# Second-layer attention: regrouping of the low-part, divide and output-split work over the key steps of each head, with query low parts computed in two halves

A Trainium2 kernel in raw Bass, reviewed for correctness before it was run.

## The reference

~~~python
import math
import jax, jax.numpy as jnp
from jax import lax
import numpy as np
D_MODEL = 1024
BATCH = 1
SEQ = 1024
DEPTH = 2
GRID_W = 64
CTX_LEN = 256
EPS = 1e-6
Q_BLOCK = 128
ROPE_THETA = 10000.0
F32 = jnp.float32
POOL_WINDOWS = (2, 4, 8, 16)
POOL_GROUP = D_MODEL // 8
POOL_WIDTH = POOL_GROUP * len(POOL_WINDOWS)
DIFF_HEADS = 4
DIFF_HEAD_DIM = 64
DIFF_V_DIM = 2 * DIFF_HEAD_DIM
DIFF_QK_WIDTH = DIFF_HEADS * 2 * DIFF_HEAD_DIM
DIFF_WIDTH = DIFF_HEADS * DIFF_V_DIM
AB_IN_WIDTH = POOL_WIDTH + 2 * DIFF_QK_WIDTH + DIFF_WIDTH
AB_OUT_WIDTH = POOL_WIDTH + DIFF_WIDTH
MLA_HEADS = 16
MLA_NOPE = 64
MLA_ROPE = 32
MLA_QK = MLA_NOPE + MLA_ROPE
MLA_V = 64
MLA_Q_RANK = 384
MLA_KV_RANK = 256
FFN_HIDDEN = -(-(8 * D_MODEL) // (3 * 256)) * 256
N_AB = (DEPTH + 1) // 2
N_MLA = DEPTH // 2
kernel_name = "hybrid_pool_diffattn_mla_prefix_dit"
def rmsnorm(x, g):
    xf = x.astype(F32)
    y = xf * lax.rsqrt(jnp.mean(xf * xf, axis=-1, keepdims=True) + EPS)
    return (y * g.astype(F32)).astype(x.dtype)
def adaln(cond, w, b):
    m = jax.nn.silu(cond) @ w + b
    return jnp.split(m, 6, axis=-1)
def modulate(h, shift, scale):
    return h * (1.0 + scale) + shift
def axial_rope(rows, rot_dim):
    n_freq = rot_dim // 4
    freqs = ROPE_THETA ** (-jnp.arange(n_freq, dtype=F32) / n_freq)
    row = jnp.repeat(jnp.arange(rows, dtype=F32), GRID_W)
    col = jnp.tile(jnp.arange(GRID_W, dtype=F32), rows)
    ang = jnp.concatenate([row[:, None] * freqs, col[:, None] * freqs], axis=-1)
    return jnp.cos(ang), jnp.sin(ang)
def apply_rope(x, cos, sin):
    shp = (cos.shape[0],) + (1,) * (x.ndim - 3) + (cos.shape[1],)
    cs, sn = cos.reshape(shp), sin.reshape(shp)
    xf = x.astype(F32)
    half = x.shape[-1] // 2
    x1, x2 = xf[..., :half], xf[..., half:]
    return jnp.concatenate([x1 * cs - x2 * sn, x1 * sn + x2 * cs], axis=-1).astype(x.dtype)
def sweep_query_blocks(core, q, *kv):
    b, n = q.shape[:2]
    nb = n // Q_BLOCK
    qb = jnp.moveaxis(q.reshape((b, nb, Q_BLOCK) + q.shape[2:]), 1, 0)
    o = lax.map(lambda qi: core(qi, *kv), qb)
    return jnp.moveaxis(o, 0, 1).reshape((b, n) + o.shape[3:])
def attn_core(q, k, v, scale):
    s = jnp.einsum('bqhd,bkhd->bhqk', q.astype(F32), k.astype(F32)) * scale
    p = jax.nn.softmax(s, axis=-1)
    return jnp.einsum('bhqk,bkhe->bqhe', p, v.astype(F32)).astype(v.dtype)
def diff_attn_core(q, k, v, lam, scale):
    s = jnp.einsum('bqhjd,bkhjd->bhjqk', q.astype(F32), k.astype(F32)) * scale
    p = jax.nn.softmax(s, axis=-1)
    pd = p[:, :, 0] - lam * p[:, :, 1]
    return jnp.einsum('bhqk,bkhe->bqhe', pd, v.astype(F32)).astype(v.dtype)
def multiscale_pool(u, pool_w, pool_scale):
    b, n, _ = u.shape
    uf = u.astype(F32)
    cs = jnp.concatenate([jnp.zeros((b, 1, POOL_WIDTH), F32), jnp.cumsum(uf, axis=1)], axis=1)
    t = jnp.arange(n)
    outs = []
    for g, w in enumerate(POOL_WINDOWS):
        lo = jnp.clip(t - w // 2, 0, n)
        hi = jnp.clip(t - w // 2 + w, 0, n)
        sl = slice(g * POOL_GROUP, (g + 1) * POOL_GROUP)
        csg = cs[:, :, sl]
        mean = (csg[:, hi] - csg[:, lo]) / (hi - lo).astype(F32)[None, :, None]
        outs.append(mean - uf[:, :, sl])
    d = jnp.stack(outs, axis=2)
    y = jnp.einsum('blgc,gce->blge', d, pool_w.astype(F32)).reshape(b, n, POOL_WIDTH)
    return (y * pool_scale.astype(F32)).astype(u.dtype)
def pool_diff_mixer(a_lat, a_ctx, w_in, w_out, pool_w, pool_scale, q_g, k_g,
                    lq1, lk1, lq2, lk2, subln_g, lam_init, cos, sin, need_ctx):
    def project(a):
        b, n, _ = a.shape
        p = a @ w_in
        u, q, k, v = jnp.split(p, [POOL_WIDTH, POOL_WIDTH + DIFF_QK_WIDTH,
                                   POOL_WIDTH + 2 * DIFF_QK_WIDTH], axis=-1)
        q = rmsnorm(q.reshape(b, n, DIFF_HEADS, 2, DIFF_HEAD_DIM), q_g)
        k = rmsnorm(k.reshape(b, n, DIFF_HEADS, 2, DIFF_HEAD_DIM), k_g)
        v = v.reshape(b, n, DIFF_HEADS, DIFF_V_DIM)
        return u, q, k, v
    lam = (jnp.exp(jnp.sum(lq1.astype(F32) * lk1.astype(F32)))
           - jnp.exp(jnp.sum(lq2.astype(F32) * lk2.astype(F32))) + lam_init)
    scale = DIFF_HEAD_DIM ** -0.5
    def finish(u, o):
        b, n, _ = u.shape
        o = rmsnorm(o, subln_g) * (1.0 - lam_init)
        mixed = jnp.concatenate([multiscale_pool(u, pool_w, pool_scale),
                                 o.reshape(b, n, DIFF_WIDTH).astype(u.dtype)], axis=-1)
        return mixed @ w_out
    u_l, q_l, k_l, v_l = project(a_lat)
    u_c, q_c, k_c, v_c = project(a_ctx)
    q_l = apply_rope(q_l, cos, sin)
    k_l = apply_rope(k_l, cos, sin)
    k_all = jnp.concatenate([k_c, k_l], axis=1)
    v_all = jnp.concatenate([v_c, v_l], axis=1)
    o_l = sweep_query_blocks(lambda qi, kk, vv: diff_attn_core(qi, kk, vv, lam, scale), q_l, k_all, v_all)
    out_l = finish(u_l, o_l)
    out_c = None
    if need_ctx:
        out_c = finish(u_c, diff_attn_core(q_c, k_c, v_c, lam, scale))
    return out_l, out_c
def mla_mixer(a_lat, a_ctx, w_dq, q_lat_g, w_uq, w_dkv, kv_lat_g, w_ukv,
              q_g, k_g, w_out, cos, sin, need_ctx):
    def keys_values(a):
        b, n, _ = a.shape
        ckv = a @ w_dkv
        c_kv = rmsnorm(ckv[..., :MLA_KV_RANK], kv_lat_g)
        k_rope = ckv[..., MLA_KV_RANK:]
        kvh = (c_kv @ w_ukv).reshape(b, n, MLA_HEADS, MLA_NOPE + MLA_V)
        k = jnp.concatenate([kvh[..., :MLA_NOPE],
                             jnp.broadcast_to(k_rope[:, :, None, :], (b, n, MLA_HEADS, MLA_ROPE))], axis=-1)
        return rmsnorm(k, k_g), kvh[..., MLA_NOPE:]
    def queries(a):
        b, n, _ = a.shape
        q = (rmsnorm(a @ w_dq, q_lat_g) @ w_uq).reshape(b, n, MLA_HEADS, MLA_QK)
        return rmsnorm(q, q_g)
    def rope_tail(t):
        return jnp.concatenate([t[..., :MLA_NOPE], apply_rope(t[..., MLA_NOPE:], cos, sin)], axis=-1)
    scale = MLA_QK ** -0.5
    k_l, v_l = keys_values(a_lat)
    k_c, v_c = keys_values(a_ctx)
    q_l = rope_tail(queries(a_lat))
    k_l = rope_tail(k_l)
    k_all = jnp.concatenate([k_c, k_l], axis=1)
    v_all = jnp.concatenate([v_c, v_l], axis=1)
    b, n, _ = a_lat.shape
    o_l = sweep_query_blocks(lambda qi, kk, vv: attn_core(qi, kk, vv, scale), q_l, k_all, v_all)
    out_l = o_l.reshape(b, n, MLA_HEADS * MLA_V) @ w_out
    out_c = None
    if need_ctx:
        o_c = attn_core(queries(a_ctx), k_c, v_c, scale)
        out_c = o_c.reshape(a_ctx.shape[0], a_ctx.shape[1], MLA_HEADS * MLA_V) @ w_out
    return out_l, out_c
def swiglu(a, wg, wu, wd):
    return (jax.nn.silu(a @ wg) * (a @ wu)) @ wd
def setup_inputs(seed: int = 0) -> dict:
    key = jax.random.key(seed)
    ks = iter(jax.random.split(key, 48))
    def nrm(shape, scale):
        return jax.random.normal(next(ks), shape, F32) * scale
    def gain(shape):
        return 1.0 + 0.1 * jax.random.normal(next(ks), shape, F32)
    D = D_MODEL
    return {
        "x": nrm((BATCH, SEQ, D), 1.0),
        "c": nrm((BATCH, D), 1.0),
        "ctx": nrm((BATCH, CTX_LEN, D), 1.0),
        "c_ctx": nrm((D,), 1.0),
        "mod_w": nrm((DEPTH, D, 6 * D), 0.5 * D ** -0.5),
        "mod_b": nrm((DEPTH, 6 * D), 0.02),
        "norm_mix_g": gain((DEPTH, D)),
        "norm_ffn_g": gain((DEPTH, D)),
        "ffn_w_gate": nrm((DEPTH, D, FFN_HIDDEN), D ** -0.5),
        "ffn_w_up": nrm((DEPTH, D, FFN_HIDDEN), D ** -0.5),
        "ffn_w_down": nrm((DEPTH, FFN_HIDDEN, D), FFN_HIDDEN ** -0.5),
        "ab_w_in": nrm((N_AB, D, AB_IN_WIDTH), D ** -0.5),
        "ab_w_out": nrm((N_AB, AB_OUT_WIDTH, D), AB_OUT_WIDTH ** -0.5),
        "pool_w": nrm((N_AB, len(POOL_WINDOWS), POOL_GROUP, POOL_GROUP), POOL_GROUP ** -0.5),
        "pool_scale": gain((N_AB, POOL_WIDTH)),
        "diff_q_norm_g": gain((N_AB, DIFF_HEAD_DIM)),
        "diff_k_norm_g": gain((N_AB, DIFF_HEAD_DIM)),
        "diff_lam_q1": nrm((N_AB, DIFF_HEAD_DIM), 0.1),
        "diff_lam_k1": nrm((N_AB, DIFF_HEAD_DIM), 0.1),
        "diff_lam_q2": nrm((N_AB, DIFF_HEAD_DIM), 0.1),
        "diff_lam_k2": nrm((N_AB, DIFF_HEAD_DIM), 0.1),
        "diff_subln_g": gain((N_AB, DIFF_V_DIM)),
        "mla_w_dq": nrm((N_MLA, D, MLA_Q_RANK), D ** -0.5),
        "mla_q_lat_g": gain((N_MLA, MLA_Q_RANK)),
        "mla_w_uq": nrm((N_MLA, MLA_Q_RANK, MLA_HEADS * MLA_QK), MLA_Q_RANK ** -0.5),
        "mla_w_dkv": nrm((N_MLA, D, MLA_KV_RANK + MLA_ROPE), D ** -0.5),
        "mla_kv_lat_g": gain((N_MLA, MLA_KV_RANK)),
        "mla_w_ukv": nrm((N_MLA, MLA_KV_RANK, MLA_HEADS * (MLA_NOPE + MLA_V)), MLA_KV_RANK ** -0.5),
        "mla_q_norm_g": gain((N_MLA, MLA_QK)),
        "mla_k_norm_g": gain((N_MLA, MLA_QK)),
        "mla_w_out": nrm((N_MLA, MLA_HEADS * MLA_V, D), (MLA_HEADS * MLA_V) ** -0.5),
    }
def reference(x, c, ctx, c_ctx, mod_w, mod_b, norm_mix_g, norm_ffn_g,
              ffn_w_gate, ffn_w_up, ffn_w_down,
              ab_w_in, ab_w_out, pool_w, pool_scale, diff_q_norm_g, diff_k_norm_g,
              diff_lam_q1, diff_lam_k1, diff_lam_q2, diff_lam_k2, diff_subln_g,
              mla_w_dq, mla_q_lat_g, mla_w_uq, mla_w_dkv, mla_kv_lat_g, mla_w_ukv,
              mla_q_norm_g, mla_k_norm_g, mla_w_out):
    n_lat = x.shape[1]
    rows = n_lat // GRID_W
    cos_d, sin_d = axial_rope(rows, DIFF_HEAD_DIM)
    cos_m, sin_m = axial_rope(rows, MLA_ROPE)
    h, hc = x, ctx
    for layer in range(DEPTH):
        last = layer == DEPTH - 1
        sh1, sc1, g1, sh2, sc2, g2 = adaln(c, mod_w[layer], mod_b[layer])
        csh1, csc1, cg1, csh2, csc2, cg2 = adaln(c_ctx, mod_w[layer], mod_b[layer])
        a_lat = modulate(rmsnorm(h, norm_mix_g[layer]), sh1[:, None], sc1[:, None])
        a_ctx = modulate(rmsnorm(hc, norm_mix_g[layer]), csh1, csc1)
        if layer % 2 == 0:
            i = layer // 2
            lam_init = 0.8 - 0.6 * math.exp(-0.3 * layer)
            m_lat, m_ctx = pool_diff_mixer(
                a_lat, a_ctx, ab_w_in[i], ab_w_out[i], pool_w[i], pool_scale[i],
                diff_q_norm_g[i], diff_k_norm_g[i], diff_lam_q1[i], diff_lam_k1[i],
                diff_lam_q2[i], diff_lam_k2[i], diff_subln_g[i], lam_init,
                cos_d, sin_d, not last)
        else:
            i = layer // 2
            m_lat, m_ctx = mla_mixer(
                a_lat, a_ctx, mla_w_dq[i], mla_q_lat_g[i], mla_w_uq[i], mla_w_dkv[i],
                mla_kv_lat_g[i], mla_w_ukv[i], mla_q_norm_g[i], mla_k_norm_g[i],
                mla_w_out[i], cos_m, sin_m, not last)
        h = h + g1[:, None] * m_lat
        f_lat = modulate(rmsnorm(h, norm_ffn_g[layer]), sh2[:, None], sc2[:, None])
        h = h + g2[:, None] * swiglu(f_lat, ffn_w_gate[layer], ffn_w_up[layer], ffn_w_down[layer])
        if not last:
            hc = hc + cg1 * m_ctx
            f_ctx = modulate(rmsnorm(hc, norm_ffn_g[layer]), csh2, csc2)
            hc = hc + cg2 * swiglu(f_ctx, ffn_w_gate[layer], ffn_w_up[layer], ffn_w_down[layer])
    return h
_drawn_inputs = setup_inputs
def setup_inputs(seed=0):
    import zlib
    import numpy as np
    out = dict(_drawn_inputs(seed))
    spreads = {}
    factors = {'ctx': 3.127,
     'pool_scale': 2.993,
     'diff_q_norm_g': 8.0,
     'diff_k_norm_g': 8.0,
     'diff_lam_q1': 8.0,
     'diff_lam_k1': 8.0,
     'diff_lam_q2': 8.0,
     'diff_lam_k2': 8.0,
     'diff_subln_g': 3.046,
     'mla_w_dq': 2.669,
     'mla_q_lat_g': 8.0,
     'mla_kv_lat_g': 7.003,
     'mla_q_norm_g': 8.0,
     'mla_k_norm_g': 8.0}
    for name, (base, spread) in spreads.items():
        noise = np.random.default_rng([zlib.crc32(name.encode()), seed]).standard_normal(out[name].shape)
        drawn = base * np.exp(spread * noise) if base else spread * noise
        out[name] = __import__('jax').numpy.asarray(drawn.astype(out[name].dtype))
    for name, factor in factors.items():
        out[name] = (out[name] * factor).astype(out[name].dtype)
    return out
~~~

## The kernel before

This version passed the check below.

Parts that the change does not touch are left out, as marked.

~~~python
from contextlib import ExitStack
import numpy as np
import concourse.bass as bass
from concourse import mybir
F32 = mybir.dt.float32
F32R = mybir.dt.float32r
ALU = mybir.AluOpType
ACT = mybir.ActivationFunctionType
AX = mybir.AxisListType
D = 1024
KT = D // 128
LAT, CTX = 1024, 256
T = LAT + CTX
DEPTH = 2
EPS = 1e-6
GRID_W = 64
HEADS0, HD0 = 4, 64
VD0 = 2 * HD0
HEADS1, NOPE, ROPE, VD1 = 16, 64, 32, 64
QK1 = NOPE + ROPE
Q_RANK, KV_RANK = 384, 256
HIDDEN = 2816
HT = HIDDEN // 128
WINDOWS = (2, 4, 8, 16)
PAD = 16
LAM_INIT = 0.8 - 0.6
BANK = 512
CHUNKS = ((0, 512), (512, 512), (1024, 256))
RANGES = ((0, LAT, 0), (LAT, T, 1))
TT = T // 128
QT = LAT // 128
VEC = {}
# ... lines 33 to 40 left out
NVEC = _vec_columns()
# ... lines 42 to 55 left out
RING = 3
AHEAD, NQ1 = 8, HEADS1 * QK1
class Env:
# ... lines 59 to 61 left out
    def sbuf(self, ctx):
        return lambda name, shape, dt: ctx.enter_context(self.nc.sbuf_tensor(name, shape, dt))
    def phase(self, ctx):
        for h in self.clearing:
            self.nc.release_semaphore(h)
        self.clearing, self.live = self.live, []
        def sem(name):
            self.live.append(self.nc.alloc_semaphore(name=name))
# ... lines 70 to 112 left out
def attention0(e, qs, ks, vs, P, p1, pt, o_sb, sq, tmp, ahi, alo, pooled, mixp, w_out):
    nc, S = e.nc, e.scratch
    N, PT, RING_P = 10 * HEADS0, 6, 6
    PAIR_COUNT, PERIODS = 5 * HEADS0, 10 * HEADS0 + 12
    first_unit = [sum(len(PAIRS0[y % 5]) for y in range(J)) for J in range(PAIR_COUNT + 1)]
    with ExitStack() as ctx:
# ... lines 119 to 138 left out
        def pair_of(u):
            J = max(y for y in range(PAIR_COUNT) if first_unit[y] <= u)
            return J, u - first_unit[J]
        def work_in(n):
            if n % 2:
                J = (n - 3) // 2
                a = [("u", unit(J - 1, 4))]
                b = [("v", unit(J - 1, 3)), ("u", unit(J, 0)), ("v", unit(J - 1, 4)), ("u", unit(J, 1))]
            else:
                J = (n - 4) // 2
# ... lines 149 to 151 left out
        SUMS_AT = [10 * h + 17 for h in range(HEADS0 - 1)] + [N + 2]
        SCALES_AT = [[min(10 * h + x, N + 1) for x in (19, 20, 21, 22, 23)] for h in range(HEADS0 - 1)] + [[N + 3] * 5]
# ... lines 154 to 164 left out
        def tbank(x):
            return TB + turn_index[x] % 2 * BANK
        def tiles(h, p):
            return 2 * p, 2 * p + 1
        with nc.Block() as block:
            @block.sync
            def _(sp):
# ... lines 172 to 181 left out
                for h in range(1, HEADS0):
                    if h >= 2:
                        sp.wait_ge(s["ctx"], 10 * (h - 1))
                    load_keys0(e, sp, ks[h % 2], h, s[f"qk{h % 2}"])
                    load_queries0(e, sp, qs[h % 2], h, s[f"qk{h % 2}"])
                    values(h)
                for y in range(4):
# ... lines 189 to 200 left out
            def _(pe):
# ... lines 202 to 209 left out
                def context(n):
# ... lines 211 to 216 left out
                    for m in range(2):
                        for x in range(2):
                            last = nc.tensor.matmul(e.ps[:, CB + m * CTX:CB + (m + 1) * CTX], qs[h % 2][:, m, q * 128:(q + 1) * 128],
                                                    ks[h % 2][:, m, x, LAT:T], start=x == 0, stop=x == 1)
                    last.then_inc(s["ctx"], 1)
                def latent(n, m):
# ... lines 223 to 225 left out
                    for a in (0, BANK):
                        for x in range(2):
                            last = nc.tensor.matmul(e.ps[:, (M0, M1)[m] + a:(M0, M1)[m] + a + BANK],
                                                    qs[h % 2][:, m, q * 128:(q + 1) * 128], ks[h % 2][:, m, x, a:a + BANK],
                                                    start=x == 0, stop=x == 1)
                    last.then_inc(s[f"lat{m}"], 1)
# ... lines 232 to 265 left out
                def extra(x):
# ... lines 267 to 273 left out
                    else:
                        _, h, p = x
                        pe.wait_ge(s["rd"], h + 1)
                        for y, q in enumerate(tiles(h, p)):
                            last = nc.tensor.transpose(e.ps[:, tbank(x) + y * 128:tbank(x) + (y + 1) * 128],
                                                       rd[:, q:q + 1].broadcast_to([128, 128]), e.ident[:])
# ... lines 280 to 476 left out
POOL_SEGS = ((PAD, 0, LAT), (3 * PAD + LAT, LAT, CTX))
POOL_W = LAT + CTX + 4 * PAD
POOL_PADS = ((0, PAD), (PAD + LAT, 3 * PAD + LAT), (POOL_W - PAD, POOL_W))
# ... lines 480 to 482 left out
def pool_mixer(e, ahi, alo, residual, x_dram, pooled, parts, weights):
    nc = e.nc
    W, G = POOL_W, len(WINDOWS)
# ... lines 486 to 579 left out
def heads1(e, cqh, cql, ckh, ckl, krt, ssb, spare):
    nc, S = e.nc, e.scratch
    KQ, KK = Q_RANK // 128, KV_RANK // 128
    NQ = HEADS1 * QK1
    OUTS, VOUTS = 8, 4
# ... lines 585 to 598 left out
    with ExitStack() as ctx:
# ... lines 600 to 613 left out
        s = {x: sem("h1_" + x) for x in (
            "cons", "whi", "wlo", "tab", "pre", "sw", "rc", "prep", "unitq", "unitk", "unitv", "sqq", "sqk", "ssq", "ssk",
            "sdq", "sdk", "rq", "rk", "rkr", "qs", "ks", "ra", "qrot", "kr", "turn", "out0", "out1", "vout")}
        wfull = [sem(f"h1_wfull{x}") for x in range(7)]
        stored = [sem(f"h1_stored{x}") for x in range(OUTS)]
        vstored = [sem(f"h1_vstored{x}") for x in range(VOUTS)]
        QB, KB, VBANK, TB = 0, 3 * BANK, (5 * BANK, 2 * BANK), 6 * BANK
        WORDER = (("q", 0), ("k", 0), ("q", 1), ("k", 1), ("q", 2), ("k", 2), ("k", 3))
# ... lines 622 to 630 left out
        TURNS = 8 * 9
# ... lines 632 to 638 left out
        WIDE, LAST = 8 * QT - 20, TURNS - 8
# ... lines 640 to 656 left out
        with nc.Block() as block:
# ... lines 658 to 699 left out
            def _(pool):
# ... lines 701 to 715 left out
                def rope_q(t):
                    x = qn[:, t % 4, :].rearrange("p (h d) -> p h d", d=QK1)
                    pool.wait_ge(s["qs"], 2 * t + 2)
                    if t:
                        pool.wait_ge(s["qrot"], t)
# ... lines 721 to 740 left out
            def _(pe):
# ... lines 742 to 744 left out
                def query(t, n):
                    if t == 0:
                        pe.wait_ge(s["wlo"], split_at("q", n) + KQ - 1)
                    elif n == 0:
                        pe.wait_ge(s["qs"], 2 * t)
                    if t and n == 2:
                        pe.wait_ge(s["vout"], 2 * t)
# ... lines 752 to 762 left out
                def value(t, n):
# ... lines 764 to 767 left out
                    if n == 1 and t:
                        pe.wait_ge(s["qs"], 2 * t + 1 if t < QT else 2 * QT)
                        if t >= QT:
                            pe.wait_ge(s["vout"], 2 * t)
                    at = value_bank(t, n)
                    project(e.ps[:, at:at + BANK], t, ckh, ckl, wkh, wkl, 2 + n, KK).then_inc(s["unitv"], 1)
                def turn(t, u):
# ... lines 775 to 779 left out
                    if n % 8 == 0:
                        pe.wait_ge(s["qrot" if which == "q" else "kr"], 2 * g + 2)
                        pe.wait_ge(s["qs" if which == "q" else "ks"], 4 * g + 4 if which == "q" else 2 * g + 2)
                    if turn_before(n) is not None:
                        pe.wait_ge(s[f"out{turn_before(n) % 2}"], turn_before(n) // 2 + 1)
                    if n >= WIDE:
                        pe.wait_ge(s["qs"], 2 * QT)
                    bank = turn_bank(n)
                    for x in range(2):
# ... lines 789 to 907 left out
            def _(dve):
# ... lines 909 to 941 left out
                def scale_q(t, half):
                    if half == 1:
                        dve.wait_ge(s["sdq"], t + 1)
                        if t:
                            dve.wait_ge(s["qs"], 2 * t)
                        nc.vector.reciprocal(rq, sdq).then_inc(s["rq"], 1)
                        dve.wait_ge(s["rq"], t + 1)
# ... lines 949 to 951 left out
                    nc.vector.tensor_tensor(qn[:, t % 4, cols].rearrange("p (h d) -> p h d", d=QK1),
                                            e.ps[:, QB + cols.start:QB + cols.stop].rearrange("p (h d) -> p h d", d=QK1),
                                            rq[:, 8 * half:8 * half + 8].rearrange("p (h o) -> p h o", o=1)
                                            .broadcast_to([128, HEADS1 // 2, QK1]), ALU.mult).then_inc(s["qs"], 1)
                def scale_k(t):
                    dve.wait_ge(s["sdk"], t + 1)
# ... lines 958 to 1023 left out
def attention1(e, oh, ol, residual, mixp, w_out, ring_at):
    nc, S = e.nc, e.scratch
    with ExitStack() as ctx:
        sb, sem = e.phase(ctx)
        ks = nc.alloc_sbuf_tensor_at("a1_k", [128, 2, 2, T], F32R, offset=ring_at)
        qs = nc.alloc_sbuf_tensor_at("a1_q", [128, 2, 2, LAT], F32R, offset=ring_at + 16 * T)
        vs = sb("a1_v", [128, 2, TT, 3 * VD1], F32R)
        p = sb("a1_p", [128, 2, LAT], F32)
# ... lines 1032 to 1036 left out
        assert nc.sbuf_base <= e.stage_at
        s = {x: sem("a1_" + x) for x in ("begun", "unit", "zero", "qkhi", "qkact", "qklo", "vhi", "vlo", "v0", "v1", "rows", "aux", "auxr", "neg", "st", "exp", "pl",
                                         "pv", "raw", "sums", "cols", "row", "rec", "last", "whole", "ohi", "out", "x")}
        OB, XB = 4 * BANK, 6 * BANK
        KS, MAXES = TT, 20
        AUX = MAXES + 2
        UNITS = {0: range(0, 3), 1: range(3, 5), 2: range(5, 8), 3: range(8, 11), 4: range(11, 14), 5: range(14, 16), 6: range(16, 18),
                 7: range(18, 20), 8: range(20, 22)}
        def whole_keys(a, b):
            return e.stage[0:QK1, a:b]
        def whole_values(par):
            return vs[:, par, :, 2 * VD1:3 * VD1].bitcast(F32)
        def high_values(par):
            return vs[:, par, :, 0:VD1]
        def low_values(par):
            return vs[:, par, :, 2 * VD1:3 * VD1]
        def whole_queries(a, b):
            return e.stage[0:QK1, T + a:T + b]
        def unit(u):
            return (u // 2, u % 2) if u < 16 else (2 * (u - 16), 2)
        def walk(eng, step):
            def head(h, par, tiles, more=True):
                for kk in range(KS):
                    step(h, par, tiles, kk, more)
            head(0, 0, (0, None))
            with each(eng, HEADS1 // 2 - 1) as i:
                head(i * 2 + 1, 1, (i, i))
                head(i * 2 + 2, 0, (i + 1, i))
            head(HEADS1 - 1, 1, (HEADS1 // 2 - 1,) * 2, False)
        with nc.Block() as block:
            @block.sync
            def _(sp):
                free_at_start(sp, [(s["auxr"], 2), (s["exp"], 8), (s["pv"], 2), (s["raw"], 1),
                                   (s["whole"], 1), (s["ohi"], 1), (s["out"], 1), (s["neg"], 1)])
                sp.sem_inc(s["begun"], 1)
                def keys_and_queries(h):
                    sp.wait_ge(s["qklo"], h * 2)
                    load_stage(e, sp, h)
                def values(h, par, first=False):
                    if not first:
                        sp.wait_ge(s["pv"], h * KS - KS + 2)
                    sp.dma_start(whole_values(par), S["v1"][:, :, bass.ds(h * VD1, VD1)].rearrange("t p v -> p t v")).then_inc(s[f"v{par}"], 16)
                def reciprocals(g):
                    sp.wait_ge(s["raw"], g + 2)
                    sp.dma_start(sums[:, :], raw[64:65, :].rearrange("o (p x) -> o p x", p=128)).then_inc(s["sums"], 16)
                    sp.wait_ge(s["cols"], g + 1)
                    sp.dma_start(S["sum"].rearrange("o (p x) -> (o p) x", p=128), cols[:, :]).then_inc(s["row"], 16)
                    sp.wait_ge(s["row"], g * 16 + 16)
                    sp.wait_ge(s["whole"], g + 1)
                    sp.dma_start(rec[:, :], S["sum"].broadcast_to([64, LAT])).then_inc(s["rec"], 16)
                for x, n in (*e.vstored, *e.stored):
                    sp.wait_ge(x, n)
                values(0, 0, True)
                values(1, 1, True)
                keys_and_queries(1)
                for k in range(KT):
                    sp.dma_start(residual[:, k, :], S["h"][k, :, :]).then_inc(s["x"], 16)
                with each(sp, HEADS1 // 2 - 1) as i:
                    keys_and_queries(i * 2 + 2)
                    values(i * 2 + 2, 0)
                    reciprocals(i * 2)
                    keys_and_queries(i * 2 + 3)
                    values(i * 2 + 3, 1)
                    reciprocals(i * 2 + 1)
                reciprocals(HEADS1 - 2)
                sp.wait_ge(s["st"], 2 * KS * HEADS1)
                for N in range(RING):
# ... lines 1104 to 1107 left out
            def _(pe):
                def aux(g, par, u, first=False):
# ... lines 1110 to 1112 left out
                    if u == 0:
                        pe.wait_ge(s["qkhi"], g * 2 + 2)
                    if u == 8:
                        pe.wait_ge(s["qkact"], g * 2 + 1)
                    if u == 16:
                        pe.wait_ge(s["qkact"], g * 2 + 2)
                    if u == MAXES:
                        pe.wait_ge(s["neg"], g + 2)
                        if first:
                            pe.wait_ge(s["unit"], 1)
                    if not first:
                        pe.wait_ge(s["auxr"], g * AUX + u + 1)
                    elif u >= 4:
                        pe.wait_ge(s["auxr"], u - 1)
                    if u >= MAXES:
                        for x in range(4):
                            q = (u - MAXES) * 4 + x
                            last = nc.tensor.matmul(e.ps[:, bank + x * 128:bank + (x + 1) * 128],
                                                    neg[:, q:q + 1].broadcast_to([128, 128]), ident[:], start=True, stop=True)
                    elif u < 16:
                        q, c = unit(u)
                        last = nc.tensor.matmul(e.ps[:, bank:bank + BANK], qs[0:QK1, par, 0, q * 128:(q + 1) * 128],
                                                ks[0:QK1, par, 0, c * BANK:(c + 1) * BANK], start=True, stop=True)
                    else:
                        for x in range(2):
                            q = unit(u)[0] + x
                            last = nc.tensor.matmul(e.ps[:, bank + x * CTX:bank + (x + 1) * CTX],
                                                    qs[0:QK1, par, 0, q * 128:(q + 1) * 128],
                                                    ks[0:QK1, par, 0, LAT:T], start=True, stop=True)
                    last.then_inc(s["aux"], 1)
                def scores(h, par, kk, x):
                    k, a = h * KS + kk, x * BANK
                    if kk == 0 and x == 0:
                        pe.wait_ge(s["auxr"], h * AUX + AUX + 2)
                        pe.wait_ge(s["qklo"], h * 2 + 2)
                    kh_, kl_ = (ks[0:QK1 + 1, par, x, kk * 128:(kk + 1) * 128] for x in range(2))
                    qh_, ql_ = (qs[0:QK1 + 1, par, y, a:a + BANK] for y in range(2))
                    pe.wait_ge(s["exp"], k * 4 + 2 * x + 2)
                    o = (kk % 2) * 2 * BANK + a
                    products(nc, e.ps[:, o:o + BANK], [(kh_, kl_, qh_, ql_)]).then_inc(s["st"], 1)
                def value(h, par, kk, x):
                    k, a = h * KS + kk, x * BANK
                    if kk == 0 and x == 0:
                        pe.wait_ge(s["vlo"], h + 1)
                        pe.wait_ge(s["raw"], h + 1)
                    vone, vl = vs[:, par, kk, 0:2 * VD1], vs[:, par, kk, 2 * VD1:3 * VD1]
                    pe.wait_ge(s["pl"], k * 2 + x + 1)
                    h_, l_ = ph[:, kk % 2, a:a + BANK], pl[:, kk % 2, a:a + BANK]
                    o = OB + a
                    nc.tensor.matmul(e.ps[:, o:o + BANK], vone, h_, start=kk == 0, stop=False)
                    nc.tensor.matmul(e.ps[0:VD1, o:o + BANK], vl, h_, start=False, stop=False)
                    last = nc.tensor.matmul(e.ps[:, o:o + BANK], vone, l_, start=False, stop=kk == KS - 1)
                    if x == 1:
                        last.then_inc(s["pv"], 1)
                def step(h, par, tiles, kk, more):
                    units = list(UNITS.get(kk, ())) if more else []
                    for x in range(2):
                        if kk < KS - 1:
                            scores(h, par, kk + 1, x)
                        elif more:
                            scores(h + 1, 1 - par, 0, x)
                        for u in units[x:x + 1]:
                            aux(h + 1, 1 - par, u)
                    value(h, par, kk, 0)
                    for u in units[2:]:
# ... lines 1178 to 1194 left out
                return buf[64 * par:64 * par + 64, bass.ds(tile, 1), 0:LAT].rearrange("p o t -> p (o t)")
            @block.vector
            def _(dve):
                def read_aux(g, par, u, first=False):
                    bank = (XB, XB + BANK, OB, OB + BANK)[u % 4] if first else XB + (u % 2) * BANK
                    dve.wait_ge(s["aux"], g * AUX + u + 1)
                    if u >= MAXES:
                        x = u - MAXES
                        nc.vector.tensor_copy(qs[QK1:QK1 + 1, par, 0, x * BANK:(x + 1) * BANK],
                                              e.ps[QK1:QK1 + 1, bank:bank + BANK]).then_inc(s["auxr"], 1)
                        return
                    q, c = unit(u)
                    if u < 16:
                        nc.vector.tensor_reduce(top[:, q:q + 1, c], e.ps[:, bank:bank + BANK], AX.X, ALU.max).then_inc(s["auxr"], 1)
                    else:
                        nc.vector.tensor_reduce(top[:, q:q + 2, c], e.ps[:, bank:bank + BANK].rearrange("p (q k) -> p q k", k=CTX),
                                                AX.X, ALU.max).then_inc(s["auxr"], 1)
                    if u == MAXES - 1:
                        dve.wait_ge(s["auxr"], g * AUX + MAXES + 2)
                        nc.vector.tensor_reduce(neg[:, :], top[:, :, :], AX.X, ALU.max, negate=True).then_inc(s["neg"], 1)
                def step(h, par, tiles, kk, more):
                    if more and kk == 0:
                        high_parts(h, h + 1, 1 - par)
                    if more:
                        for u in UNITS.get(kk, ()):
                            if u == 0:
                                dve.wait_ge(s["neg"], h + 2)
                            read_aux(h + 1, 1 - par, u)
                    if tiles[1] is not None and kk == 1:
                        recip(h - 1)
                    if more and kk == 3:
                        queries_low(h + 1, 1 - par)
                    if more and kk == 4:
                        keys_low(h + 1, 1 - par)
                    if tiles[1] is not None and kk == 5:
                        dve.wait_ge(s["rec"], h * 16)
                        divide(h - 1, 1 - par)
                    if more and kk == 7:
                        values_low(h + 1, 1 - par)
                    if tiles[1] is not None and kk == 8:
                        low(h - 1, 1 - par, tiles[1])
                def values_low(g, par):
                    dve.wait_ge(s["vhi"], g + 1)
                    nc.vector.tensor_tensor(low_values(par), whole_values(par), high_values(par).bitcast(F32), ALU.subtract)\
                      .then_inc(s["vlo"], 1)
                def high_parts(h, g, par):
                    if not isinstance(h, int) or h:
                        dve.wait_ge(s["st"], h * 2 * KS)
                    dve.wait_ge(e.stage_k, g * 16 + 16)
                    nc.vector.tensor_copy(ks[0:QK1, par, 0, 0:LAT], whole_keys(0, LAT)).then_inc(s["qkhi"], 1)
                    dve.wait_ge(e.stage_q, g * 16 + 16)
                    nc.vector.tensor_copy(qs[0:QK1, par, 0, 0:BANK], whole_queries(0, BANK)).then_inc(s["qkhi"], 1)
                def keys_low(g, par):
                    dve.wait_ge(s["qkhi"], g * 2 + 2)
                    dve.wait_ge(s["qkact"], g * 2 + 2)
                    nc.vector.tensor_tensor(ks[0:QK1, par, 1, :], whole_keys(0, T), ks[0:QK1, par, 0, :].bitcast(F32),
                                            ALU.subtract).then_inc(s["qklo"], 1)
                def queries_low(g, par):
                    dve.wait_ge(s["qkhi"], g * 2 + 2)
                    dve.wait_ge(s["qkact"], g * 2 + 1)
                    nc.vector.tensor_tensor(qs[0:QK1, par, 1, :], whole_queries(0, LAT), qs[0:QK1, par, 0, :].bitcast(F32),
                                            ALU.subtract).then_inc(s["qklo"], 1)
                def recip(g):
                    dve.wait_ge(s["sums"], g * 16 + 16)
                    nc.vector.reciprocal(cols[:, :], sums[:, :]).then_inc(s["cols"], 1)
                def recip_last(g, x):
                    if x == 0:
                        dve.wait_ge(s["raw"], g + 2)
                        dve.wait_ge(s["whole"], g + 1)
                    nc.vector.reciprocal(rec[:, x * 128:(x + 1) * 128], raw[64:128, x * 128:(x + 1) * 128]).then_inc(s["last"], 1)
                def divide(g, par):
                    dve.wait_ge(s["out"], g + 1)
                    nc.vector.tensor_tensor(whole[64 * par:64 * par + 64, :], raw[0:64, :], rec[:, :],
                                            ALU.mult).then_inc(s["whole"], 1)
                def low(g, par, tile):
                    dve.wait_ge(s["ohi"], g + 2)
                    nc.vector.tensor_tensor(place(ol, par, tile), whole[64 * par:64 * par + 64, :],
                                            place(oh, par, tile).bitcast(F32), ALU.subtract).then_inc(s["out"], 1)
                nc.vector.tensor_copy(ident[:], e.ident[:]).then_inc(s["unit"], 1)
                for u in range(AUX):
                    read_aux(0, 0, u, True)
                walk(dve, step)
                for x in range(QT):
                    recip_last(HEADS1 - 1, x)
                dve.wait_ge(s["last"], QT)
                divide(HEADS1 - 1, 1)
                low(HEADS1 - 1, 1, HEADS1 // 2 - 1)
                dve.wait_ge(s["out"], HEADS1 + 1)
            @block.scalar
            def _(act):
                def step(h, par, tiles, kk, more):
                    k = h * KS + kk
                    for x in range(2):
                        act.wait_ge(s["st"], k * 2 + x + 1)
                        if x == 0:
                            act.wait_ge(s["pv"], k + 1)
                        c = slice(x * BANK, (x + 1) * BANK)
                        b = e.ps[:, (kk % 2) * 2 * BANK + x * BANK:(kk % 2) * 2 * BANK + (x + 1) * BANK]
                        nc.scalar.activation(ph[:, kk % 2, c], b, ACT.Exp).then_inc(s["exp"], 1)
                        nc.scalar.activation(p[:, kk % 2, c], b, ACT.Exp).then_inc(s["exp"], 1)
                    if more and kk == 1:
                        queries_high(h + 1, 1 - par)
                    if more and kk == 2:
                        keys_high(h + 1, 1 - par)
                    if more and kk == 5:
                        values_high(h + 1, 1 - par)
                    if kk == 0 and tiles[1] is not None:
                        copy_out(h - 1)
                    if kk == 8 and tiles[1] is not None:
                        high(h - 1, 1 - par, tiles[1])
                def queries_high(g, par):
                    act.wait_ge(e.stage_q, g * 16 + 16)
                    nc.scalar.activation(qs[0:QK1, par, 0, BANK:LAT], whole_queries(BANK, LAT), ACT.Copy).then_inc(s["qkact"], 1)
                def keys_high(g, par):
                    act.wait_ge(e.stage_k, g * 16 + 16)
                    nc.scalar.activation(ks[0:QK1, par, 0, LAT:T], whole_keys(LAT, T), ACT.Copy).then_inc(s["qkact"], 1)
                def values_high(g, par):
                    act.wait_ge(s[f"v{par}"], (g - par) * 8 + 16)
                    nc.scalar.activation(high_values(par), whole_values(par), ACT.Copy).then_inc(s["vhi"], 1)
                def copy_out(g):
                    act.wait_ge(s["pv"], g * KS + KS + 2)
                    act.wait_ge(s["whole"], g + 1)
                    nc.scalar.activation(raw[:, :], e.ps[:, OB:OB + LAT], ACT.Copy).then_inc(s["raw"], 1)
                def high(g, par, tile):
                    act.wait_ge(s["whole"], g + 2)
                    nc.scalar.activation(place(oh, par, tile), whole[64 * par:64 * par + 64, :], ACT.Copy).then_inc(s["ohi"], 1)
                for x, n in e.vstored:
                    act.wait_ge(x, n)
                act.wait_ge(e.stage_k, 16)
                nc.scalar.activation(ks[0:QK1, 0, 0, 0:LAT], whole_keys(0, LAT), ACT.Copy).then_inc(s["qkhi"], 1)
                act.wait_ge(e.stage_q, 16)
                nc.scalar.activation(qs[0:QK1, 0, 0, 0:BANK], whole_queries(0, BANK), ACT.Copy).then_inc(s["qkhi"], 1)
                queries_high(0, 0)
                keys_high(0, 0)
                values_high(0, 0)
                walk(act, step)
                copy_out(HEADS1 - 1)
                high(HEADS1 - 1, 1, HEADS1 // 2 - 1)
            @block.gpsimd
            def _(pool):
                def step(h, par, tiles, kk, more):
                    k = h * KS + kk
                    for x in range(2):
                        pool.wait_ge(s["exp"], k * 4 + 2 * x + 2 + 8)
                        c = slice(x * BANK, (x + 1) * BANK)
                        nc.gpsimd.tensor_tensor(pl[:, kk % 2, c], p[:, kk % 2, c], ph[:, kk % 2, c].bitcast(F32),
                                                ALU.subtract).then_inc(s["pl"], 1)
                for x, n in e.stored:
                    pool.wait_ge(x, n)
                zeros = p[:].rearrange("p x t -> p (x t)")[QK1:QK1 + 1, :]
                nc.gpsimd.memset(zeros, 0.0).then_inc(s["zero"], 1)
                pool.wait_ge(s["zero"], 1)
                def rows(par):
                    for dst, one in ((ks[QK1:QK1 + 1, par, 0, :], 1.0), (ks[QK1:QK1 + 1, par, 1, :], 0.0), (qs[QK1:QK1 + 1, par, 1, :], 0.0)):
                        nc.gpsimd.tensor_scalar(dst, zeros[:, 0:dst.shape[1]], one, 1.0, ALU.add, ALU.mult).then_inc(s["rows"], 1)
                    pool.wait_ge(s["rows"], 4 * par + 3)
                    nc.gpsimd.tensor_scalar(vs[:, par, :, VD1:2 * VD1], e.sel[:, 2:2 + VD1].rearrange("p (o v) -> p o v", o=1)
                                            .broadcast_to([128, TT, VD1]), 1.0, 1.0, ALU.mult, ALU.mult).then_inc(s["rows"], 1)
                    pool.wait_ge(s["rows"], 4 * par + 4)
                pool.wait_ge(s["qkhi"], 2)
                pool.wait_ge(s["qkact"], 2)
                for whole, hi, lo in ((whole_keys(0, T), ks[0:QK1, 0, 0, :], ks[0:QK1, 0, 1, :]),
                                      (whole_queries(0, LAT), qs[0:QK1, 0, 0, :], qs[0:QK1, 0, 1, :])):
                    nc.gpsimd.tensor_tensor(lo, whole, hi.bitcast(F32), ALU.subtract).then_inc(s["qklo"], 1)
                rows(0)
                pool.wait_ge(s["vhi"], 1)
                nc.gpsimd.tensor_tensor(low_values(0), whole_values(0), high_values(0).bitcast(F32), ALU.subtract).then_inc(s["vlo"], 1)
                pool.wait_ge(s["vlo"], 1)
                rows(1)
                walk(pool, step)
                for N in range(RING):
                    split_block(e, pool, mixp, 0, N, 1024)
def krb_sq(krt, sq):
    return sq[:, 0:TT * ROPE].rearrange("p (t f) -> p t f", f=ROPE)
def partial(nc, out, pairs, k0, k1):
    n = len(pairs)
    for k in range(k0, k1):
        sh, sl, mh, ml = pairs[k]
        for x, (a, b) in enumerate(((sh, mh), (sh, ml), (sl, mh))):
            last = nc.tensor.matmul(out, a, b, start=k == 0 and x == 0, stop=k == n - 1 and x == 2)
    return last
def mixer_ffn(e, name, stream, h, hi, lo, n_tok, w_out, w_ffn, layer, hidden, latents=None, out=None, mixp=None, split=0):
    nc = e.nc
    chunks = [c for c in CHUNKS if c[0] < n_tok]
    n = len(chunks)
    pairs = HT // 2
    which = 2 * layer + 1
    sg, hm, hh, hl = hidden
    slots = lambda at, count: [(at + x) % 3 for x in range(count)]
    ahead = RING if mixp else 0
    mixp = mixp or Piece(stream, slots(0, 2 * KT), 1)
    first = Piece(stream, slots(16, 4), 1)
    mid = Piece(stream, slots(20, 6), pairs - 1)
# ... lines 1388 to 1391 left out
    NJ, NA = len(jobs), KT
    UNITS = n * KT
    ST = 7 * BANK
    KV, KR, Q0 = 2, 2, 3
    with ExitStack() as ctx:
# ... lines 1397 to 1400 left out
        ROWS = 1 if latents else 2
# ... lines 1402 to 1431 left out
        if latents:
# ... lines 1433 to 1442 left out
            TB = 6 * BANK
        else:
            stored = sem(f"{name}_stored")
            GATE, DOWN, UP = (0, 1, 2, 3, 6, 7, 8), (4, 5, 9, 10), tuple(range(11, 18))
            HALVES, PRODUCTS = 18, 14
            QUARTERS = (0, 0), (1, 1), (1, 0), (0, 1)
# ... lines 1449 to 1488 left out
        NB = len(uses)
# ... lines 1490 to 1498 left out
        with nc.Block() as block:
# ... lines 1500 to 1562 left out
            def _(pool):
# ... lines 1564 to 1630 left out
                def downs(i, old, j, at, p=mid):
                    arrived(i, j, p)
                    settle(HALVES + j)
                    for c in range(2):
                        half(i, old, at[c], weight_half(j, c, p))
                def iteration(i, old, *more):
                    pair(i, old, 0, GATE, 0, (*more, lambda: downs(i, old, 2, DOWN[:2])))
                    downs(i, old, 3, DOWN[2:])
                    pair(i, old, 4, UP, 4, ())
# ... lines 1640 to 2340 left out
def layer0_rest(e, stream, h, hi, lo, w_out, w_ffn, latents, mixp, slots_at, hi_at, gated, split):
    nc, name, layer = e.nc, "l0", 0
    CTX_CHUNK, LATENT = CHUNKS[2], CHUNKS[:2]
# ... lines 2344 to 2355 left out
    CB = 6 * pairs
    passes = [(2, 0), (1,)]
    jobs = [(P, m, c) for P, cs in enumerate(passes) for m in range(KT) for c in cs]
    NJ, NA = len(jobs), 2 * KT
    NB = 2 * KT
    ST = 7 * BANK
    KV, KR, Q0 = 2, 2, 3
    OWN, BOTH, ROWS = 24, 24, 48
    IN_MIX, SHARED = 14, 32
    UNITS = 3 * KT
    GATE, DOWN, UP = (0, 1, 2, 3, 6, 7, 8), (4, 5, 9, 10), tuple(range(11, 18))
    HALVES, PRODUCTS = 18, 14
    QUARTERS = (0, 0), (1, 1), (1, 0), (0, 1)
    pbank = [x % 6 * BANK for x in range(PRODUCTS)]
    with ExitStack() as ctx:
# ... lines 2371 to 2417 left out
        TB = 6 * BANK
# ... lines 2419 to 3468 left out
def front(e, hi, lo, x, qs, ks):
    nc, S = e.nc, e.scratch
    V, K, Q, U = V0, K0, Q0_, U0
    PEMODS, FIRST, MODS, LATER, RAW = 8, 8, 16, 24, 2
    H = HEADS0
    with ExitStack() as ctx:
# ... lines 3475 to 3489 left out
        FOUTS = 5
# ... lines 3491 to 3510 left out
        MB, ST = 5 * BANK, 7 * BANK
        SPREAD = (6 * BANK, 5 * BANK, 6 * BANK)
        UNITS = 3 * KT
# ... lines 3514 to 3551 left out
        with nc.Block() as block:
            @block.sync
            def _(sp):
# ... lines 3555 to 3606 left out
                for i, (p, t) in enumerate(SEQ0):
# ... lines 3608 to 3624 left out
                    if (p, t) == (U, 9):
                        sp.wait_ge(s["vdone"], 2 * (FIRST + LATER))
                        landed(ordinal["t", 18] + 1)
                        for m in range(2):
                            load_queries0(e, sp, qs, 0, e.pre_q[m], (m,))
                    if p == K and t == 9:
                        sp.wait_ge(s["rot"], QT)
# ... lines 3632 to 4105 left out
def program(nc, dram, out):
# ... lines 4107 to 4109 left out
    with top:
        sb = e.sbuf(top)
        def sem(name):
            return top.enter_context(nc.semaphore(name))
        e.scratch = {n: nc.dram_tensor("scratch_" + n, shape, dt, kind="Internal").ap() for n, shape, dt in (
# ... lines 4115 to 4118 left out
        e.ps = top.enter_context(nc.psum_tensor("ps", [128, 8 * BANK], F32))
# ... lines 4120 to 4142 left out
        with nc.Block() as block:
# ... lines 4144 to 4147 left out
            def _(pe):
                pe.sem_inc(e.w_used, RING)
        def acts(c, name, n_tok=T, tiles=KT):
            return (e.sbuf(c)(name + "_hi", [128, tiles, n_tok], F32R), e.sbuf(c)(name + "_lo", [128, tiles, n_tok], F32R))
        left = -(-nc.sbuf_base // 32) * 32
        def at_left(name, offset, shape, dt):
            return nc.alloc_sbuf_tensor_at(name, shape, dt, offset=left + offset)
        ks = [at_left(f"a0_k{x}", 139264 - 30720 * x, [128, 2, 2, T], F32R) for x in range(2)]
        qs = [at_left(f"a0_q{x}", 159744 - 30720 * x, [128, 2, T], F32R) for x in range(2)]
        with ExitStack() as c:
            hi = e.sbuf(c)("mix0_hi", [128, KT, T], F32R)
            at = -(-nc.sbuf_base // 32) * 32
            x = e.sbuf(c)("x0", [128, KT, T], F32)
            lo = nc.alloc_sbuf_tensor_at("mix0_lo", [128, KT, T], F32R, offset=at)
            front(e, hi, lo, x, qs[0], ks[0])
        late = ExitStack()
        h = late.enter_context(nc.sbuf_tensor("residual0", [128, KT, T], F32, side="right"))
# ... lines 4165 to 4170 left out
        with ExitStack() as c:
            hid = e.sbuf(c)("hidden0", [128, 4, T], F32R)
            with ExitStack() as c2:
# ... lines 4174 to 4185 left out
                G = len(WINDOWS)
# ... lines 4187 to 4192 left out
                minus, scaled = (at_left(f"pm_{x}", 8 * POOL_W + 2048 * y, [128, G, 128], F32) for y, x in enumerate(("minus", "scaled")))
                attention0(e, qs, ks, vs, P, (e.squares, p1), pt, o_sb, sq, tmp, hi[:, 4:8, :], lo[:, 4:8, :], (u, pw, edge), mixp, dram["w_out0"])
                gated = e.sbuf(c2)("gated0", [128, 2, T], F32)
                e.sbuf(c2)("ring0", [128, 3 * RING * 1024], F32)
# ... lines 4197 to 4239 left out
def _lay_out(i):
    A = {k: np.asarray(v) for k, v in i.items()}
# ... lines 4242 to 4264 left out
    d["w_down1"] = np.concatenate([_columns(kv[:, :KV_RANK]), _columns(np.tile(kv[:, KV_RANK:], (1, 4))),
# ... lines 4266 to 4286 left out
    for name, key in (("q_g0", "diff_q_norm_g"), ("k_g0", "diff_k_norm_g")):
        put(name, np.tile(A[key][0], 2)[:, None])
# ... lines 4289 to 4303 left out
def kernel(**inputs):
# ... lines 4305 to 4308 left out
    dram = {k: nc.dram_tensor("in_" + k, v.shape, mybir.dt.from_np(v.dtype), kind="ExternalInput").ap()
            for k, v in arrays.items()}
    out = nc.dram_tensor("out_0", (KT, 128, LAT), F32, kind="ExternalOutput").ap()
# ... lines 4312 to 4315 left out
~~~

## The change

The change evens out the vector engine's work over the ten key steps of a head in `attention1`. The low part of the queries is computed in two 512-column halves at steps 2 and 3. The divide and the output split move to earlier steps, while the key low part moves to step 5 and the value low part to step 6. Each head now raises `qklo` three times, so the waits on that semaphore and the gpsimd prologue for head 0 follow the new count.

~~~diff
--- before.py
+++ after.py
@@ -1069,9 +1069,9 @@
                 free_at_start(sp, [(s["auxr"], 2), (s["exp"], 8), (s["pv"], 2), (s["raw"], 1),
                                    (s["whole"], 1), (s["ohi"], 1), (s["out"], 1), (s["neg"], 1)])
                 sp.sem_inc(s["begun"], 1)
                 def keys_and_queries(h):
-                    sp.wait_ge(s["qklo"], h * 2)
+                    sp.wait_ge(s["qklo"], h * 3)
                     load_stage(e, sp, h)
                 def values(h, par, first=False):
                     if not first:
                         sp.wait_ge(s["pv"], h * KS - KS + 2)
@@ -1143,9 +1143,9 @@
                 def scores(h, par, kk, x):
                     k, a = h * KS + kk, x * BANK
                     if kk == 0 and x == 0:
                         pe.wait_ge(s["auxr"], h * AUX + AUX + 2)
-                        pe.wait_ge(s["qklo"], h * 2 + 2)
+                        pe.wait_ge(s["qklo"], h * 3 + 3)
                     kh_, kl_ = (ks[0:QK1 + 1, par, x, kk * 128:(kk + 1) * 128] for x in range(2))
                     qh_, ql_ = (qs[0:QK1 + 1, par, y, a:a + BANK] for y in range(2))
                     pe.wait_ge(s["exp"], k * 4 + 2 * x + 2)
                     o = (kk % 2) * 2 * BANK + a
@@ -1221,18 +1221,18 @@
                                 dve.wait_ge(s["neg"], h + 2)
                             read_aux(h + 1, 1 - par, u)
                     if tiles[1] is not None and kk == 1:
                         recip(h - 1)
-                    if more and kk == 3:
-                        queries_low(h + 1, 1 - par)
-                    if more and kk == 4:
-                        keys_low(h + 1, 1 - par)
-                    if tiles[1] is not None and kk == 5:
+                    if more and kk in (2, 3):
+                        queries_low(h + 1, 1 - par, kk - 2)
+                    if tiles[1] is not None and kk == 4:
                         dve.wait_ge(s["rec"], h * 16)
                         divide(h - 1, 1 - par)
-                    if more and kk == 7:
+                    if more and kk == 5:
+                        keys_low(h + 1, 1 - par)
+                    if more and kk == 6:
                         values_low(h + 1, 1 - par)
-                    if tiles[1] is not None and kk == 8:
+                    if tiles[1] is not None and kk == 7:
                         low(h - 1, 1 - par, tiles[1])
                 def values_low(g, par):
                     dve.wait_ge(s["vhi"], g + 1)
                     nc.vector.tensor_tensor(low_values(par), whole_values(par), high_values(par).bitcast(F32), ALU.subtract)\
@@ -1248,12 +1248,15 @@
                     dve.wait_ge(s["qkhi"], g * 2 + 2)
                     dve.wait_ge(s["qkact"], g * 2 + 2)
                     nc.vector.tensor_tensor(ks[0:QK1, par, 1, :], whole_keys(0, T), ks[0:QK1, par, 0, :].bitcast(F32),
                                             ALU.subtract).then_inc(s["qklo"], 1)
-                def queries_low(g, par):
-                    dve.wait_ge(s["qkhi"], g * 2 + 2)
-                    dve.wait_ge(s["qkact"], g * 2 + 1)
-                    nc.vector.tensor_tensor(qs[0:QK1, par, 1, :], whole_queries(0, LAT), qs[0:QK1, par, 0, :].bitcast(F32),
+                def queries_low(g, par, x):
+                    if x == 0:
+                        dve.wait_ge(s["qkhi"], g * 2 + 2)
+                    else:
+                        dve.wait_ge(s["qkact"], g * 2 + 1)
+                    a, b = x * BANK, (x + 1) * BANK
+                    nc.vector.tensor_tensor(qs[0:QK1, par, 1, a:b], whole_queries(a, b), qs[0:QK1, par, 0, a:b].bitcast(F32),
                                             ALU.subtract).then_inc(s["qklo"], 1)
                 def recip(g):
                     dve.wait_ge(s["sums"], g * 16 + 16)
                     nc.vector.reciprocal(cols[:, :], sums[:, :]).then_inc(s["cols"], 1)
@@ -1299,9 +1302,9 @@
                     if more and kk == 5:
                         values_high(h + 1, 1 - par)
                     if kk == 0 and tiles[1] is not None:
                         copy_out(h - 1)
-                    if kk == 8 and tiles[1] is not None:
+                    if kk == 6 and tiles[1] is not None:
                         high(h - 1, 1 - par, tiles[1])
                 def queries_high(g, par):
                     act.wait_ge(e.stage_q, g * 16 + 16)
                     nc.scalar.activation(qs[0:QK1, par, 0, BANK:LAT], whole_queries(BANK, LAT), ACT.Copy).then_inc(s["qkact"], 1)
@@ -1353,9 +1356,10 @@
                     pool.wait_ge(s["rows"], 4 * par + 4)
                 pool.wait_ge(s["qkhi"], 2)
                 pool.wait_ge(s["qkact"], 2)
                 for whole, hi, lo in ((whole_keys(0, T), ks[0:QK1, 0, 0, :], ks[0:QK1, 0, 1, :]),
-                                      (whole_queries(0, LAT), qs[0:QK1, 0, 0, :], qs[0:QK1, 0, 1, :])):
+                                      (whole_queries(0, BANK), qs[0:QK1, 0, 0, 0:BANK], qs[0:QK1, 0, 1, 0:BANK]),
+                                      (whole_queries(BANK, LAT), qs[0:QK1, 0, 0, BANK:LAT], qs[0:QK1, 0, 1, BANK:LAT])):
                     nc.gpsimd.tensor_tensor(lo, whole, hi.bitcast(F32), ALU.subtract).then_inc(s["qklo"], 1)
                 rows(0)
                 pool.wait_ge(s["vhi"], 1)
                 nc.gpsimd.tensor_tensor(low_values(0), whole_values(0), high_values(0).bitcast(F32), ALU.subtract).then_inc(s["vlo"], 1)
~~~

## The check

The check is the build for the chip, then a run in the instruction-level simulator with its race detector on. The run must end, and the outputs must be finite and agree with the reference within bounds. The ways it can end:

A. it passes
B. a data race: two accesses to the same memory (SBUF, PSUM or DRAM) that nothing orders, a PSUM bank conflict among them
C. a semaphore race: a wait that different increments can meet, or an increment or clear that is not ordered with a wait and can change what the wait sees
D. deadlock or hang: instructions wait on each other for ever, whether the build finds the cycle, the simulator stops, or the run times out
E. NaN or inf turns up in an output or on the way
F. wrong values: finite, but they differ from the reference by more than the check allows
G. a read of memory that was never written or still holds another tile's data, or an access out of bounds
H. the build refuses the kernel: no space, an operand or instruction that the hardware rules do not allow, or a check of the builder such as low-precision accumulation
I. the chip stops the program with an error

## The review, before the run

**`qklo` counts.** Head 0 gets three increments from the gpsimd tuple loop: keys, then two query halves. Every later head gets three from vector: `queries_low` at kk 2 and 3, `keys_low` at kk 5.
- Sync waits `h * 3` before `load_stage`, so all lows of heads 0..h-1 are done.
- Tensor waits `h * 3 + 3`, so all lows of heads 0..h are done. Head 15 needs 48, and 16 × 3 = 48.
- The producer change from gpsimd to vector is ordered. Vector's lows for head 1 need `stage_k` at 32, and that load follows sync's wait for 3.
- Tensor's wait for head h precedes the `aux` units that vector reads at kk 0 of that head. Those reads come before the next increments at kk 2.

**Stage reuse.** Scalar also reads the stage, in `queries_high` and `keys_high`. `keys_low` still waits `qkact >= g * 2 + 2`, and its own increment is needed for the count of three. Both scalar reads are therefore ordered before the reload.

**Query halves.**
- Half 0 reads `qs[..., 0, 0:BANK]`, written by vector's second `qkhi` increment, and waits `g * 2 + 2`.
- Half 1 reads only `BANK:LAT`, written by scalar's first `qkact` increment of the head, and waits `g * 2 + 1`. Scalar issues queries at kk 1 and keys at kk 2, so that value means the queries.
- Dropping the other wait from each half is safe because the column ranges are disjoint.
- `high_parts` waited for both stage DMAs on the same engine.
- Tensor's old reads of this parity belong to head h-1. They are closed by `dve.wait_ge(s["st"], h * 2 * KS)` at kk 0, since `st` starts at zero.

**Divide at kk 4.** It waits `rec >= h * 16`. That follows `reciprocals(h-1)`, which needs `copy_out(h-1)` (scalar, kk 0), `recip(h-1)` (vector, kk 1) and `whole >= h`. The sync instructions ahead of it need `qklo >= 3(h+1)` and `pv >= 10h + 2`, both reached in head h-1. Nothing there depends on vector work after kk 4. `raw` is ordered through `rec`, and the reuse of `whole` through `out >= g + 1`.

**Tensor against a vector stalled at kk 4.** Units 11..13 are read before the divide in that step, so tensor can issue 14 and 15 at kk 5. It stops at unit 16, which needs unit 14 read. Neither `raw`, `cols` nor `rec` needs unit 16, so no cycle forms.

**Output split.** Scalar's `high` at kk 6 waits for the divide from vector's kk 4. Vector's `low` at kk 7 waits for `ohi` from scalar's kk 6. Vector first reads units 18 and 19. These need scalar's exponentials of kk 6, which precede `high`, so there is no circular wait.

**Values.** `values_high` stays at scalar kk 5, and `values_low` at kk 6 waits `vhi >= g + 1`. The in-place overwrite of the whole values remains ordered. The value DMA waits for the last reader of that parity through `pv`.

**Ends of the walk.**
- Head 0 has `tiles[1]` None, so it does no divide or split.
- Head 15 has `more` false, so it computes no lows. It needs `rec` at 240, supplied by the trailing `reciprocals(14)`.
- After the walk, `whole` is 16 and `out` is 16, as `recip_last` and `divide(15)` require.

**DRAM `sum`.** The row write for g waits for `recip(g)`. In vector order that comes after `divide(g-1)`, which waited for the earlier `rec` read.

**Shapes and numerics.** Both halves are 96 × 512, and the SBUF inputs start at partition 0. The subtraction is elementwise, so splitting it changes no value. The PSUM bank schedule is untouched.

**Least trust.** The omitted tensor prologue could hold another `qklo` wait with the old factor. All visible uses are updated, and the wait inside `scores` already covers head 0. A smaller doubt is one more distinct loop expression on tensor, though factors 10 and 22 already build.

Chances: A 91%, B 3%, C 1%, D 2%, E 0.5%, F 1%, G 0.5%, H 0.8%, I 0.2%.

Forecast: A

## The result

The version passed the check. It also gave the right result on a Trainium2 chip.

## Which parts matter

Each of these was run through the same check:

- the change without its part at lines 1073 to 1073 (from `sp.wait_ge(s["qklo"], h * 2)`) of the kernel before: failed with a data race ("RaceCondition: Single-core race (core 0) / WRITE(stage_2827) without proper synchronization with prior op READ(stage_2827) which is Pool instruction #1204, but this WRITE is only synchronized with Pool instructions through #1203. The current op is SDMA packets on HWDGE queue of SP (qSPDynamicHW) engines 0,1,2,3,4,5,6,7,8,9,10,11,12,13,14,15 (#475 on engine 0). / Prior Instruction I-16077 :  PL TensorTensor out=[dt.float32r@a1_q_13560_set+1536:[[4096, 96], [1, 512]]] in=[dt.float32@stage_2827_set+1792:[[2304, 96], [1, 512]], dt.float32@a1_q_13560_set+512:")
- the change without its part at lines 1147 to 1147 (from `pe.wait_ge(s["qklo"], h * 2 + 2)`) of the kernel before: passed the check

## Why

**The count of three.** Head 0's low parts come from gpsimd, now through a three-entry tuple: keys, `whole_queries(0, BANK)`, `whole_queries(BANK, LAT)`. Each later head gets three from vector: `queries_low` at kk 2 and 3, and `keys_low` at kk 5. So heads 0..h-1 give exactly 3h, which is what sync's `sp.wait_ge(s["qklo"], h * 3)` asks before `load_stage(e, sp, h)`.

The run with this line left at `h * 2` decides the point. `keys_and_queries(1)` then needs only 2, the keys and the first query half. The tool reports a write to the stage that is synchronized with Pool only through #1203, while Pool #1204, a prior reader of it, is not ordered before the write. The read is at stage offset 1792 = T + BANK = 1280 + 512, and its output is at `a1_q` offset 1536 = 1024 + 512. That is the third subtraction, the second half of head 0's queries. The wait on three increments is the line that closes this race.

**The tensor wait.** `pe.wait_ge(s["qklo"], h * 3 + 3)` states the right number, but the run with `h * 2 + 2` also passed. From head 1 on, the line above it explains why: `pe.wait_ge(s["auxr"], h * AUX + AUX + 2)` needs unit 21 of head h to be read. With two credits from `free_at_start`, the total is 22(h+1) + 2. Vector reads units 20 and 21 at kk 8, behind all three low instructions of that head in its own queue. The message's wording, "synchronized with Pool instructions through #1203", suggests that the detector counts a later instruction of an engine as covering its earlier ones.

For head 0 the lows are on gpsimd, so `auxr` does not cover them. The likely cover is a wait on `rows`, which gpsimd raises after the three lows, but tensor's prologue is among the left-out lines. No run shown settles this.

**The halves.** Half 0 reads columns vector wrote in `high_parts` and waits `qkhi`. Half 1 reads columns scalar wrote in `queries_high` and waits `qkact >= g * 2 + 1`. Scalar issues queries at kk 1 and keys at kk 2, so the odd value means the queries. Exchanging those two scalar steps would let half 1 pass on the wrong increment (not run).

**Scalar's reads of the stage.** Sync does not wait on `qkact`. These reads are covered because `keys_low` still waits `qkact >= g * 2 + 2` before giving one of the three increments; for head 0 the gpsimd prologue waits for `qkact` to reach 2.

**The earlier divide.** Sync's order before `reciprocals(h-1)` is `keys_and_queries(h+1)`, then `values(h+1)`. These need 3(h+1) lows and `pv >= 10h + 2`, all raised by head h-1's work. Vector's divide at kk 4 of head h therefore waits for nothing that stands behind it in vector's order. While it stalls, tensor can go on as far as unit 16, and the reciprocal chain needs no unit from there on.

**The output split.** Scalar's `high` at kk 6 waits for the divide at vector's kk 4, and vector's `low` at kk 7 waits for `high`. Had `high` stayed at scalar's kk 8, vector's `low` at kk 7 would have waited for a later scalar step, which is a hang if that step needs vector work behind `low`. No such variant was run.

**A short prologue.** Had the gpsimd tuple kept two entries, sync in `keys_and_queries(1)` would wait for 3 with 2 raised. The third could come only from vector's later lows for head 1, which wait for that very load. That would be a hang (not run).

## On a chip

Little is left open here, since this version also gave the right result on a Trainium2 chip. The Trainium skill's VectorE page warns that a Vector instruction whose two SBUF inputs start in different quadrants can hang together with a later Vector instruction. By the code, each new half reads both inputs from partition 0, so the split adds no such case.

## The review in hindsight

The forecast was right. The deciding step was the count of producers against both waits: "Head 0 gets three increments from the gpsimd tuple loop", then three per head from vector, met by `h * 3` and `h * 3 + 3`. The run with sync's line left at `h * 2` confirms that this count carries the stage reuse.

One point could have gone further. The review takes the tensor wait as the line that proves "all lows of heads 0..h are done". The run with `h * 2 + 2` passed, so the check does not depend on that factor. From head 1 on, the `auxr` wait printed one line above already follows vector's lows in program order.

The place named for least trust, an old factor in the omitted tensor prologue, is not settled directly. The passing run with an old factor inside `scores` makes it a mild worry on tensor.

## What to carry to other kernels

When one producing instruction is split in two, recount every wait on its semaphore, the prologue's producers included. A threshold left at the old factor is met too early (by `h` increments for sync's line here), and the run with that line unchanged shows it as a write over a buffer with a prior reader that nothing orders before the write. A wait that can be weakened without failing the check may be covered by another wait on later work, so find that cover before calling either line redundant.
